# A change to a kernel

A Trainium2 kernel in Tile. Each change is traced through the code before it is run; then its result is given, and at the end why.

## The inputs

From the reference program:

~~~python
D_MODEL = 2048
BATCH = 1
SEQ = 256
DEPTH = 1
MEM_TOKENS = 256
ML_HEADS = 6
ML_DQK = 128
ML_DV = 256
ML_CONV = 4
ML_CHUNK = 64
RET_HEADS = 6
RET_DQK = 128
RET_DV = 256
RET_CHUNK = 64
XA_HEADS = 4
XA_DH = 256
ROPE_BASE = 10000.0
EPS = 1e-6
N_BRANCH = 3
ML_QK = ML_HEADS * ML_DQK
ML_V = ML_HEADS * ML_DV
RET_QK = RET_HEADS * RET_DQK
RET_V = RET_HEADS * RET_DV
XA_W = XA_HEADS * XA_DH
IN_SIZES = (ML_QK, ML_QK, ML_V, ML_V, ML_V, ML_HEADS, ML_HEADS,
            RET_QK, RET_QK, RET_V, RET_V, XA_W, XA_W, N_BRANCH * D_MODEL)
N_IN = sum(IN_SIZES)
kernel_name = "hybrid_mlstm_retention_memxattn_gated"
_drawn_inputs = setup_inputs
def setup_inputs(seed: int = 0) -> dict:
    key = jax.random.key(seed)
    ks = jax.random.split(key, 17)
    f32 = jnp.float32
    def nrm(k, shape, scale):
        return jax.random.normal(k, shape, f32) * scale
    x = nrm(ks[0], (BATCH, SEQ, D_MODEL), 1.0)
    mem = nrm(ks[1], (BATCH, MEM_TOKENS, D_MODEL), 1.0)
    positions = jnp.broadcast_to(jnp.arange(SEQ, dtype=jnp.int32), (BATCH, SEQ))
    ln_g = 1.0 + nrm(ks[2], (DEPTH, D_MODEL), 0.02)
    mem_ln_g = 1.0 + nrm(ks[3], (DEPTH, D_MODEL), 0.02)
    w_in = nrm(ks[4], (DEPTH, D_MODEL, N_IN), D_MODEL ** -0.5)
    f_off = sum(IN_SIZES[:6])
    b_in = nrm(ks[5], (DEPTH, N_IN), 0.01)
    b_in = b_in.at[:, f_off:f_off + ML_HEADS].add(jnp.linspace(3.0, 6.0, ML_HEADS, dtype=f32))
    conv_w = nrm(ks[6], (DEPTH, ML_CONV, 2 * ML_QK), ML_CONV ** -0.5)
    conv_b = nrm(ks[7], (DEPTH, 2 * ML_QK), 0.01)
    ml_hnorm_g = 1.0 + nrm(ks[8], (DEPTH, ML_V), 0.02)
    ret_hnorm_g = 1.0 + nrm(ks[9], (DEPTH, RET_V), 0.02)
    w_mem_kv = nrm(ks[10], (DEPTH, D_MODEL, 2 * XA_W), D_MODEL ** -0.5)
    w_br_ml = nrm(ks[11], (DEPTH, ML_V, D_MODEL), ML_V ** -0.5)
    w_br_ret = nrm(ks[12], (DEPTH, RET_V, D_MODEL), RET_V ** -0.5)
    w_br_xa = nrm(ks[13], (DEPTH, XA_W, D_MODEL), XA_W ** -0.5)
    w_out = nrm(ks[14], (DEPTH, D_MODEL, D_MODEL), D_MODEL ** -0.5)
    final_g = 1.0 + nrm(ks[15], (D_MODEL,), 0.02)
    return {"x": x, "mem": mem, "positions": positions, "ln_g": ln_g, "mem_ln_g": mem_ln_g,
            "w_in": w_in, "b_in": b_in, "conv_w": conv_w, "conv_b": conv_b,
            "ml_hnorm_g": ml_hnorm_g, "ret_hnorm_g": ret_hnorm_g, "w_mem_kv": w_mem_kv,
            "w_br_ml": w_br_ml, "w_br_ret": w_br_ret, "w_br_xa": w_br_xa, "w_out": w_out,
            "final_g": final_g}
def setup_inputs(seed=0):
    import zlib
    import numpy as np
    out = dict(_drawn_inputs(seed))
    spreads = {}
    factors = {'ln_g': 3.907,
     'mem_ln_g': 30.419,
     'conv_b': 64.0,
     'ml_hnorm_g': 200.0,
     'ret_hnorm_g': 135.775,
     'final_g': 20.598}
    for name, (base, spread) in spreads.items():
        noise = np.random.default_rng([zlib.crc32(name.encode()), seed]).standard_normal(out[name].shape)
        drawn = base * np.exp(spread * noise) if base else spread * noise
        out[name] = __import__('jax').numpy.asarray(drawn.astype(out[name].dtype))
    for name, factor in factors.items():
        out[name] = (out[name] * factor).astype(out[name].dtype)
    return out
~~~

## The kernel

This version passes the check below. Parts that the changes do not touch are left out, as marked.

~~~python
import numpy as np
from contextlib import ExitStack
import concourse.bass as bass
import concourse.tile as tile
from concourse import mybir
from concourse._compat import with_exitstack
F32 = mybir.dt.float32
F32R = mybir.dt.float32r
I32 = mybir.dt.int32
AF = mybir.ActivationFunctionType
ALU = mybir.AluOpType
AX = mybir.AxisListType
PSUM = bass.MemoryType.PSUM
P = 128
D = 2048
T = 256
NKT = D // P
NML = 6
NXA = 4
EPS = 1e-6
NEG = -1e30
LA = 3
NSPLIT = 4
NRAW = 3
NWARM = 10
CST_W = NKT + 48 + 12 * 3 + 1 + 64 + P + T
def _cols():
    qk, v = 768, 1536
    o_mlq = 0
    o_mlk = o_mlq + qk
    o_mlv = o_mlk + qk
    o_mlo = o_mlv + v
    o_mlz = o_mlo + v
    o_i = o_mlz + v
    o_f = o_i + 6
    o_rq = o_f + 6
    o_rk = o_rq + qk
    o_rv = o_rk + qk
    o_rz = o_rv + v
    o_xq = o_rz + v
    o_xz = o_xq + 1024
    o_g = o_xz + 1024
    def r(a, n):
        return list(range(a, a + n))
    ch = []
    for p in range(2):
        ch.append(("mk", p, "w_mem_kv", r(512 * p, 512)))
        ch.append(("mv", p, "w_mem_kv", r(1024 + 512 * p, 512)))
    for p in range(2):
        ch.append(("xq", p, "w_in", r(o_xq + 512 * p, 512)))
        ch.append(("xz", p, "w_in", r(o_xz + 512 * p, 512)))
        if p == 0:
            ch.append(("if", 0, "w_in", r(o_f, 6) + r(o_i, 6)))
    for c in range(4):
        ch.append(("g", (2, c), "w_in", r(o_g + 4096 + 512 * c, 512)))
    for c in range(4):
        ch.append(("br", (2, c), "w_br_xa", r(512 * c, 512)))
    for p in range(3):
        ch.append(("mqk", p, "w_in", r(o_mlq + 256 * p, 256) + r(o_mlk + 256 * p, 256)))
        ch.append(("mvv", p, "w_in", r(o_mlv + 512 * p, 512)))
        ch.append(("mo", p, "w_in", r(o_mlo + 512 * p, 512)))
        ch.append(("mz", p, "w_in", r(o_mlz + 512 * p, 512)))
    for c in range(4):
        ch.append(("g", (0, c), "w_in", r(o_g + 512 * c, 512)))
    for c in range(4):
        ch.append(("br", (0, c), "w_br_ml", r(512 * c, 512)))
    for p in range(3):
        ch.append(("rqk", p, "w_in", r(o_rq + 256 * p, 256) + r(o_rk + 256 * p, 256)))
        ch.append(("rvv", p, "w_in", r(o_rv + 512 * p, 512)))
        ch.append(("rz", p, "w_in", r(o_rz + 512 * p, 512)))
    for c in range(4):
        ch.append(("g", (1, c), "w_in", r(o_g + 2048 + 512 * c, 512)))
    for c in range(4):
        ch.append(("br", (1, c), "w_br_ret", r(512 * c, 512)))
    for c in range(3):
        ch.append(("out", c, "w_out", r(512 * c, 512)))
    for c in range(2):
        ch.append(("fin", c, "w_out", r(1536 + 256 * c, 256)))
    return ch
_ROWS = {"w_in": 2048, "w_mem_kv": 2048, "w_br_xa": 1024, "w_br_ml": 1536, "w_br_ret": 1536, "w_out": 2048}
class Job:
    def __init__(self, gen, deps=()):
        self.gen = gen
        self.deps = [d for d in deps if d is not None]
        self.done = False
    def ready(self):
        return all(d.done for d in self.deps)
    def step(self):
        try:
            next(self.gen)
        except StopIteration:
            self.done = True
class Background:
    def __init__(self):
        self.jobs = []
        self.turn = 0
    def add(self, gen, deps=()):
        j = Job(gen, deps)
        self.jobs.append(j)
        return j
    def step(self):
        act = [j for j in self.jobs if j.ready()][:2]
        if not act:
            return
        self.turn += 1
        j = act[self.turn % len(act)]
        j.step()
        if j.done:
            self.jobs.remove(j)
    def finish(self, jobs):
        while any(not j.done for j in jobs):
            self.step()
@with_exitstack
def body(ctx, tc, A, out):
    nc = tc.nc
    V, S, G, PE = nc.vector, nc.scalar, nc.gpsimd, nc.tensor
    sb = ctx.enter_context(tc.tile_pool(name="sb", bufs=1))
    pp = ctx.enter_context(tc.tile_pool(name="pp", bufs=1, space=PSUM))
    ctx.enter_context(tc.manual_schedule())
    names = {}
    def til(tag, shape, dt=F32, bufs=1):
        names[tag] = names.get(tag, 0) + 1
        return sb.tile(shape, dt, tag=tag, name=f"{tag}_{names[tag]}", bufs=bufs)
    def bank(tag="bg", bufs=4):
        names[tag] = names.get(tag, 0) + 1
        return pp.tile([P, 512], F32, tag=tag, name=f"{tag}_{names[tag]}", bufs=bufs)
    def stage(w=512):
        return til("st", [P, 512], bufs=4)[:, :w]
    def f32(ap):
        return ap.bitcast(F32)
    bg = Background()
    chunks = _cols()
    stream = []
    wi = 0
    aux = {6: [("ss", "mem", 0, 0)], 7: [("ss", "mem", 1, 1)], 10: [("xT", "x", 0, 0)], 11: [("xT", "x", 1, 1)],
           15: [("ss", "x", 0, 0)], 17: [("ss", "x", 1, 1)]}
    for ci, (kind, idx, wname, cols) in enumerate(chunks):
        if kind == "if":
            stream.append(("if", ci, 0))
            continue
        for kg in range(_ROWS[wname] * len(cols) // (P * D)):
            stream.append(("w", ci, kg, wi))
            wi += 1
    NS = len(stream)
    raws = {}
    halves = {}
    memG = til("memG", [P, NKT])
    S.dma_start(memG, A["mem_ln_g"])
    memraw = til("aTl", [P, NKT, T])
    ones = til("ones", [P, P])
    G.memset(ones, 1.0)
    nhalf = til("nhalf", [P, 4])
    G.memset(nhalf, -0.5)
    S.copy(til("warm", [P, 1]), ones[:, 0:1])
    wps = bank()
    for _ in range(NWARM):
        PE.matmul(wps[:, :P], lhsT=ones, rhs=ones, start=True, stop=True)
    memTh = til("mgd", [P, NKT, T], F32R)
    memTl = til("oT1", [P, NKT, T], F32R)
    scr = til("gs", [P, 16, 256])
    aux_buf = [til("oT2", [P, D]), scr[:, :8, :].rearrange("p a t -> p (a t)")]
    def dma(si):
        e = stream[si]
        t = til("raw", [P, D], bufs=NRAW)
        raws[si] = t
        if e[0] == "w" and e[3] == 6:
            nc.sync.dma_start(cst, A["cst"])
            nc.sync.dma_start(posi, A["positions"])
        if e[0] == "w" and e[3] == 20:
            bg.add(trig_job())
        if e[0] == "w" and e[3] == 40:
            nc.sync.dma_start(dret, A["dret"])
        if e[0] == "w":
            src = A["w"][e[3]]
            if si == 0:
                for k in range(4):
                    nc.sync.dma_start(memraw[:, k, :], A["memT"][:, k, :])
                    nc.sync.dma_start(t[:, k * 512:(k + 1) * 512], src[:, k * 512:(k + 1) * 512])
            elif si < NRAW:
                for k in range(2):
                    kt = 4 * si + 2 * k
                    nc.sync.dma_start(memraw[:, kt:kt + 2, :], A["memT"][:, kt:kt + 2, :])
                    nc.sync.dma_start(t[:, k * 1024:(k + 1) * 1024], src[:, k * 1024:(k + 1) * 1024])
            else:
                nc.sync.dma_start(t, src)
        elif e[0] == "if":
            nc.sync.dma_start(t, A["w_if"])
        if e[0] == "w":
            for x in aux.get(e[3], ()):
                src = A[x[1]][x[2]] if x[0] == "ss" else A["xT"][:, x[2] * D:(x[2] + 1) * D]
                nc.sync.dma_start(aux_buf[x[3]], src)
    for si in range(NRAW):
        dma(si)
    nc.sync.dma_start(memraw[:, 4 * NRAW:, :], A["memT"][:, 4 * NRAW:, :])
    cst = til("cst", [P, CST_W])
    off = [0]
    def part(w):
        off[0] += w
        return cst[:, off[0] - w:off[0]]
    xG, convw, convb = part(NKT), part(48).rearrange("p (b k) -> p b k", k=4), part(12)
    hg = {"ml_hnorm_g": part(12), "ret_hnorm_g": part(12)}
    bif, freq, ident, mask = part(1), part(64), part(P), part(T)
    posi = til("posi", [P, 2], I32)
    dret = til("dret", [P, NML, T])
    aTh = til("aTh", [P, NKT, T], F32R)
    aTl = til("aTl", [P, NKT, T], F32R)
    ssq = {n: til("ss_" + n, [P, 2]) for n in ("mem", "x")}
    rms = {n: til("r_" + n, [P, 2]) for n in ("mem", "x")}
    def split_act(h, l, src, g):
        S.activation(h, src, AF.Copy, bias=0.0, scale=g)
        V.scalar_tensor_tensor(l, src, g, f32(h), op0=ALU.mult, op1=ALU.subtract)
    def split_one(wh, wl, raw):
        S.copy(wh, raw)
        V.tensor_tensor(wl, raw, f32(wh), op=ALU.subtract)
    units, extra = [], []
    for si, e in enumerate(stream):
        if e[0] == "w":
            for x in aux.get(e[3], ()):
                extra.extend((x, i) for i in range(4 if x[0] == "xT" else 1))
        for hf in range(2):
            units.append((si, hf))
# ... lines 222 to 229 left out
        raw = raws[si]
# ... lines 231 to 250 left out
    def split_aux(e, hf):
        raw = aux_buf[e[3]]
        if e[0] == "ss":
            n, tb = e[1], e[2]
            S.activation(raw, raw, AF.Square, accum_out=ssq[n][:, tb:tb + 1])
            if tb == 1:
                V.tensor_scalar(ssq[n], ssq[n], 1.0 / D, EPS, op0=ALU.mult, op1=ALU.add)
                G.tensor_tensor(rms[n], ssq[n], nhalf[:, :2], op=ALU.pow)
        else:
            for k in range(2 * hf, 2 * hf + 2):
                kt = e[2] * 8 + k
                split_act(aTh[:, kt, :], aTl[:, kt, :], raw[:, k * T:(k + 1) * T], xG[:, kt:kt + 1])
    cosT = til("cosT", [P, 2, 64])
    sinT = til("sinT", [P, 2, 64])
    inv2pi = _inv2pi_parts()
    def trig_job():
        posf = til("posf", [P, 2])
        G.tensor_copy(posf, posi)
        ang, a1, a2, pr, fr, acc, it = (scr[:, 8 + i, :P] for i in range(7))
        a1, it = a1.bitcast(F32R), it.bitcast(I32)
        for tb in range(2):
            G.tensor_scalar(ang[:, tb * 64:(tb + 1) * 64], freq, posf[:, tb:tb + 1], None, op0=ALU.mult)
        yield
        yield
        S.copy(a1, ang)
        yield
        G.tensor_tensor(a2, ang, f32(a1), op=ALU.subtract)
        def wrap(x):
            G.tensor_copy(it, x)
            G.tensor_copy(fr, it)
            G.tensor_tensor(x, x, fr, op=ALU.subtract)
        yield
        first = True
        for c in reversed(inv2pi):
            for a in (a2, a1):
                if first:
                    G.tensor_scalar(acc, f32(a), c, None, op0=ALU.mult)
                    wrap(acc)
                    first = False
                else:
                    G.tensor_scalar(pr, f32(a), c, None, op0=ALU.mult)
                    wrap(pr)
                    G.tensor_tensor(acc, acc, pr, op=ALU.add)
                    wrap(acc)
                yield
                yield
        big = 12582912.0
        for dst, off in ((sinT, 0.0), (cosT, 0.25)):
            if off:
                yield
                G.tensor_scalar(acc, acc, off, None, op0=ALU.add)
            G.tensor_scalar(fr, acc, big, None, op0=ALU.add)
            G.tensor_scalar(fr, fr, big, None, op0=ALU.subtract)
            G.tensor_tensor(pr, acc, fr, op=ALU.subtract)
            G.tensor_scalar(pr, pr, 0.49999997, -0.49999997, op0=ALU.min, op1=ALU.max)
            yield
            yield
            S.activation(dst.rearrange("p a b -> p (a b)"), pr, AF.Sin, bias=0.0, scale=6.2831853)
        yield
    MT = til("MT", [P, T], F32R)
    sel = til("sel", [P, NML], F32R)
    cT = til("cT", [P, 2, P])
    enm = til("enm", [P, 2, NML])
    def gate_rows_job(psif):
        rows = iter([0, 1, 2, 3, 4, 5, 6, 7, 15])
        R = lambda: scr[:, next(rows), :]
        RT = R()
        G.memset(RT, 0.0)
        rb = bank()
        for tb in range(2):
            dg = stage(128)
            V.tensor_scalar(dg, ident, rms["x"][:, tb:tb + 1], None, op0=ALU.mult)
            PE.matmul(rb[:, tb * P:(tb + 1) * P], lhsT=ones, rhs=dg, start=True, stop=True)
        rbs = R()
        S.copy(rbs, rb[:, :T])
        fi = R()[:38]
        S.copy(fi, psif[64:102, :T])
        V.tensor_tensor(fi, fi, psif[:38, :T], op=ALU.add)
        V.tensor_tensor(fi, fi, rbs[:38], op=ALU.mult)
        V.tensor_scalar(fi, fi, bif[:38, 0:1], None, op0=ALU.add)
        yield
        f = fi[:6]
# ... lines 333 to 336 left out
        S.activation(e, e, AF.Exp, bias=0.0, scale=-1.0)
        u = R()[:6]
        V.tensor_scalar(u, e, 1.0, None, op0=ALU.add)
        ln = R()[:6]
        S.activation(ln, u, AF.Ln)
        V.tensor_scalar(u, u, 1.0, None, op0=ALU.subtract)
        V.tensor_tensor(e, e, u, op=ALU.subtract)
        yield
        V.tensor_tensor(ln, ln, e, op=ALU.add)
        lf = u
        V.scalar_tensor_tensor(lf, f, 0.0, ln, op0=ALU.min, op1=ALU.subtract)
        b = R()[:6]
        for tb in range(2):
            sl = slice(tb * P, (tb + 1) * P)
            V.tensor_tensor_scan(b[:, sl], ones[:6], lf[:, sl], 0.0, op0=ALU.mult, op1=ALU.add)
        a = RT[:6]
        V.tensor_tensor(a, ti, b, op=ALU.subtract)
        yield
        zero = R()
        G.memset(zero, 0.0)
        G.tensor_copy(MT, zero)
        V.tensor_tensor(sel, ident[:, 0:6], ident[:, 32:38], op=ALU.add)
        M = zero[:6]
        V.tensor_tensor_scan(M[:, :P], a[:, :P], a[:, :P], 0.0, op0=ALU.max, op1=ALU.max)
        mp = til("mp", [P, 1])[:6]
# ... lines 362 to 367 left out
        yield
        ps = bank()
        for tb in range(2):
            PE.transpose(ps[:, tb * P:(tb + 1) * P], RT[:, tb * P:(tb + 1) * P], ident)
        S.copy(cT.rearrange("p a b -> p (a b)"), ps[:, :T])
        S.activation(enm, cT[:, :, 64:70], AF.Exp)
        yield
    tr = {}
    vals = {}
    gz = {}
    jobs = {}
    outT = {}
    def evac(ps, bias, dst, r):
        V.scalar_tensor_tensor(dst, ps, r, bias, op0=ALU.mult, op1=ALU.add)
    def transposes_job(us, dst, off=0, tbs=(0, 1)):
        yield
        for tb in tbs:
            ps = bank()
            for j in range(4):
                PE.transpose(ps[:, j * P:(j + 1) * P], us[tb][:, j * P:(j + 1) * P], ident)
            S.copy(dst[:, :, off + tb * P:off + (tb + 1) * P], ps.rearrange("p (j t) -> p j t", j=4))
            yield
    def xa_core(h):
        p, hh = divmod(h, 2)
        kT, qT, v, z = tr["k", p], tr["q", p], vals["x", p], gz["x", p]
        ps = bank()
        for tb in range(2):
            for db in range(2):
# ... lines 396 to 400 left out
        V.tensor_scalar(nm, nm, 0.0625, None, op0=ALU.mult)
        pr = til("core", [P, 512], bufs=4)
        for tb in range(2):
# ... lines 404 to 407 left out
        ps = bank()
        for tb in range(2):
# ... lines 410 to 415 left out
        ps = bank()
        o = til("core", [P, 512], bufs=4)
        for tb in range(2):
# ... lines 419 to 422 left out
        for tb in range(2):
# ... lines 424 to 427 left out
    def out_transposes(o, h, g):
        ps = bank()
        for db in range(2):
            for tb in range(2):
                c = (db * 2 + tb) * P
                PE.transpose(ps[:, c:c + P], o[:, tb * T + db * P:tb * T + (db + 1) * P], ident)
        if g is None:
            hv, lv = (out_part(x, 2 * h, 2).rearrange("p a t -> p (a t)") for x in "hl")
            S.copy(hv, ps)
            V.tensor_tensor(lv, ps, f32(hv), op=ALU.subtract)
        else:
            for db in range(2):
                k = 2 * h + db
                split_act(out_part("h", k)[:, 0], out_part("l", k)[:, 0], ps[:, db * T:(db + 1) * T], g[:, k:k + 1])
        yield
    def conv_job(us, p):
        uT = til("q", [P, 4, 260])
        V.memset(uT[:, :, 0:3], 0.0)
        yield from transposes_job(us, uT, off=3)
        y = scr[:, 8:12, :]
        for j in range(4):
            blk = (0 if j < 2 else 6) + 2 * p + j % 2
            V.tensor_scalar(y[:, j, :], uT[:, j, 0:T], convw[:, blk, 0:1], convb[:, blk:blk + 1],
                            op0=ALU.mult, op1=ALU.add)
            for k in range(1, 4):
                V.scalar_tensor_tensor(y[:, j, :], uT[:, j, k:k + T], convw[:, blk, k:k + 1], y[:, j, :],
                                       op0=ALU.mult, op1=ALU.add)
            yield
        qk = til("k", [P, 4, T], bufs=2)
        S.activation(qk, y, AF.Sigmoid)
        yf, qf = y.rearrange("p a t -> p (a t)"), qk.rearrange("p a t -> p (a t)")
        G.tensor_tensor(qf, qf, yf, op=ALU.mult)
        tr["m", p] = qk
        yield
    def head_norm(ps, h, z, hh, den=None):
        st = til("bst", [P, 2, 6], bufs=2)
        mv = til("bmv", [P, 2, 2], bufs=2)
        o = til("core", [P, 512], bufs=4)
        for tb in range(2):
            V.bn_stats(st[:, tb, :], ps[tb])
            V.bn_aggr(mv[:, tb, :], st[:, tb, :])
        rs = til("rs", [P, 2], bufs=2)
        if den is not None:
            V.reciprocal(den, den)
            V.tensor_tensor(rs, mv[:, :, 1], den, op=ALU.mult)
            V.tensor_tensor(rs, rs, den, op=ALU.mult)
            V.tensor_scalar(rs, rs, EPS, None, op0=ALU.add)
        else:
            V.tensor_scalar(rs, mv[:, :, 1], EPS, None, op0=ALU.add)
        G.tensor_tensor(rs, rs, nhalf[:, :2], op=ALU.pow)
        for tb in range(2):
            V.scalar_tensor_tensor(o[:, tb * T:(tb + 1) * T], ps[tb], mv[:, tb, 0:1],
                                   z[:, tb, hh * T:(hh + 1) * T], op0=ALU.subtract, op1=ALU.mult)
        if den is not None:
            G.tensor_tensor(rs, rs, den, op=ALU.mult)
        yield
        for tb in range(2):
            S.activation(o[:, tb * T:(tb + 1) * T], o[:, tb * T:(tb + 1) * T], AF.Copy, bias=0.0,
                         scale=rs[:, tb:tb + 1])
        return o
    def ml_core(h):
        p, hh = divmod(h, 2)
        mb = bank()
        PE.matmul(mb[:, :T], lhsT=sel[:, h:h + 1].to_broadcast([P, P]), rhs=MT, start=True, stop=True)
        dm = til("core", [P, 512], bufs=4)
        V.scalar_tensor_tensor(dm[:, :T], mb[:, :T], -1.0, mask, op0=ALU.mult, op1=ALU.add)
        dd = til("core", [P, 512], bufs=4)
        S.activation(dd[:, P:2 * P], mb[:, P:T], AF.Exp, bias=cT[:, 0, 32 + h:33 + h], scale=-1.0)
        S.activation(dd[:, 0:P], dm[:, :P], AF.Exp, bias=cT[:, 0, h:h + 1])
        S.activation(dd[:, 2 * P:3 * P], dm[:, P:T], AF.Exp, bias=cT[:, 1, h:h + 1])
        yield
        qk, v, z = tr["m", p], vals["m", p], gz["m", p]
        q, k = qk[:, hh, :], qk[:, 2 + hh, :]
        s = bank()
        PE.matmul(s[:, :T], lhsT=k[:, :P], rhs=q, start=True, stop=True)
        PE.matmul(s[:, T:T + P], lhsT=k[:, P:], rhs=q[:, P:], start=True, stop=True)
        V.scalar_tensor_tensor(dd[:, :3 * P], s[:, :3 * P], float(P) ** -0.5, dd[:, :3 * P],
                               op0=ALU.mult, op1=ALU.mult)
        yield
        ps = [bank(), bank()]
        vv = [v[:, tb, hh, :] for tb in range(2)]
        PE.matmul(ps[0][:, :T + 1], lhsT=dd[:, :P], rhs=vv[0], start=True, stop=True)
        PE.matmul(ps[1][:, :T + 1], lhsT=dd[:, P:2 * P], rhs=vv[0], start=True, stop=False)
        PE.matmul(ps[1][:, :T + 1], lhsT=dd[:, 2 * P:3 * P], rhs=vv[1], start=False, stop=True)
        den = til("den", [P, 2], bufs=2)
        for tb in range(2):
            pd = ps[tb][:, T:T + 1]
            V.tensor_tensor(den[:, tb:tb + 1], pd, enm[:, tb, h:h + 1], op=ALU.max)
            V.scalar_tensor_tensor(den[:, tb:tb + 1], pd, -1.0, den[:, tb:tb + 1], op0=ALU.mult, op1=ALU.max)
        o = yield from head_norm([p[:, :T] for p in ps], h, z, hh, den)
        yield
        yield from out_transposes(o, h, hg["ml_hnorm_g"])
    def rope_job(us, p):
        cs = [[t[:, tb, None, :].to_broadcast([P, 8, 64]) for t in (cosT, sinT)] for tb in range(2)]
        rot = []
        for tb in range(2):
            u = us[tb].rearrange("p (g d) -> p g d", d=64)
            a, b = til("core", [P, 512], bufs=4), til("core", [P, 512], bufs=4)
            av, bv = (x.rearrange("p (g d) -> p g d", d=64) for x in (a, b))
            V.tensor_tensor(av, u, cs[tb][0], op=ALU.mult)
            V.tensor_tensor(bv, u, cs[tb][1], op=ALU.mult)
            y = us[tb].rearrange("p (g e d) -> p g e d", e=2, d=64)
            av = a.rearrange("p (g e d) -> p g e d", e=2, d=64)
            bv = b.rearrange("p (g e d) -> p g e d", e=2, d=64)
            V.tensor_tensor(y[:, :, 0, :], av[:, :, 0, :], bv[:, :, 1, :], op=ALU.subtract)
            V.tensor_tensor(y[:, :, 1, :], bv[:, :, 0, :], av[:, :, 1, :], op=ALU.add)
            yield
        qk = til("k", [P, 4, T], bufs=2)
        tr["r", p] = qk
        yield from transposes_job(us, qk)
    def ret_core(h):
        p, hh = divmod(h, 2)
        qk, v, z = tr["r", p], vals["r", p], gz["r", p]
        q, k = qk[:, hh, :], qk[:, 2 + hh, :]
        s = bank()
        PE.matmul(s[:, :T], lhsT=k[:, :P], rhs=q, start=True, stop=True)
        PE.matmul(s[:, T:T + P], lhsT=k[:, P:], rhs=q[:, P:], start=True, stop=True)
        dd = til("core", [P, 512], bufs=4)
        V.tensor_tensor(dd[:, :T], s[:, :T], dret[:, h, :], op=ALU.mult)
        V.tensor_tensor(dd[:, T:T + P], s[:, T:T + P], dret[:, h, :P], op=ALU.mult)
        yield
        ps = bank()
        vv = [v[:, tb, hh * T:(hh + 1) * T] for tb in range(2)]
        PE.matmul(ps[:, :T], lhsT=dd[:, :P], rhs=vv[0], start=True, stop=True)
        PE.matmul(ps[:, T:], lhsT=dd[:, P:2 * P], rhs=vv[0], start=True, stop=False)
        PE.matmul(ps[:, T:], lhsT=dd[:, 2 * P:3 * P], rhs=vv[1], start=False, stop=True)
        o = yield from head_norm([ps[:, :T], ps[:, T:]], h, z, hh)
        yield
        yield from out_transposes(o, h, hg["ret_hnorm_g"])
    gs = {}
    merged = [None]
    bigy = {}
    st_out = til("ssy", [P, 2, 5])
    def silu_into(dst, ps, bias, r, extra=None):
        zu = stage()
        evac(ps, bias, zu, r)
        S.activation(dst, zu, AF.Sigmoid)
        G.tensor_tensor(dst, dst, zu, op=ALU.mult)
        if extra is not None:
            G.tensor_tensor(dst, dst, extra, op=ALU.mult)
    def sigmoid_job(t):
        yield
        S.activation(t, t, AF.Sigmoid)
    def new_outT():
        outT[0], outT[1] = til("oT1", [P, NKT, T], F32R), til("oT2", [P, 8, T], F32R)
    def out_part(x, k, n=1):
        k += 12 * (x == "l")
        return outT[0][:, k:k + n] if k < NKT else outT[1][:, k - NKT:k - NKT + n]
    def merge_job(c, us):
        yield
        ps = [bank(), bank()]
        for j in range(4):
            for tb in range(2):
                PE.transpose(ps[j // 2][:, (j % 2) * T + tb * P:(j % 2) * T + (tb + 1) * P],
                             us[tb][:, j * P:(j + 1) * P], ident)
        for i in range(2):
            h = outT["mh"][:, 4 * c + 2 * i:4 * c + 2 * i + 2, :].rearrange("p a t -> p (a t)")
            l = outT["ml"][:, 4 * c + 2 * i:4 * c + 2 * i + 2, :].rearrange("p a t -> p (a t)")
            S.copy(h, ps[i])
            V.tensor_tensor(l, ps[i], f32(h), op=ALU.subtract)
        yield
    core_jobs = {"x": [], "m": [], "r": []}
    mjobs = []
    def finish(ci, ps, bias, tbs=(0, 1)):
        kind, idx, _, _ = chunks[ci]
        r = rms["x"]
        if kind == "mk":
            us = [stage(), stage()]
            for tb in range(2):
                S.activation(us[tb], ps[tb], AF.Copy, bias=0.0, scale=rms["mem"][:, tb:tb + 1])
            tr["k", idx] = til("k", [P, 4, T], bufs=2)
            jobs["k", idx] = bg.add(transposes_job(us, tr["k", idx]))
        elif kind == "mv":
            vals["x", idx] = til("v", [P, 2, 512], bufs=2)
            for tb in range(2):
                S.activation(vals["x", idx][:, tb, :], ps[tb], AF.Copy, bias=0.0,
                             scale=rms["mem"][:, tb:tb + 1])
        elif kind in ("xq", "mqk", "rqk"):
            us = [stage(), stage()]
            for tb in range(2):
                evac(ps[tb], bias, us[tb], r[:, tb:tb + 1])
            if kind == "xq":
                tr["q", idx] = til("q", [P, 4, 260])[:, :, :T]
                jobs["q", idx] = bg.add(transposes_job(us, tr["q", idx]))
            elif kind == "mqk":
                jobs["m", idx] = bg.add(conv_job(us, idx))
            else:
                jobs["r", idx] = bg.add(rope_job(us, idx))
        elif kind == "mvv":
            v = til("v", [P, 2, 2, T + 1], bufs=2)
            vals["m", idx] = v
            G.memset(v[:, :, :, T:T + 1], 1.0)
            for tb in range(2):
                V.scalar_tensor_tensor(v[:, tb, :, :T], ps[tb].rearrange("p (a d) -> p a d", a=2), r[:, tb:tb + 1],
                                       bias.rearrange("p (a d) -> p a d", a=2), op0=ALU.mult, op1=ALU.add)
        elif kind == "rvv":
            v = til("v", [P, 2, 512], bufs=2)
            vals["r", idx] = v
            for tb in range(2):
                evac(ps[tb], bias, v[:, tb, :], r[:, tb:tb + 1])
        elif kind == "mo":
            t = til("gz", [P, 2, 512], bufs=2)
            gz["o", idx] = t
            for tb in range(2):
                evac(ps[tb], bias, t[:, tb, :], r[:, tb:tb + 1])
                S.activation(t[:, tb, :], t[:, tb, :], AF.Sigmoid)
        elif kind in ("xz", "mz", "rz"):
            n = kind[0]
            if idx == 0:
                new_outT()
            t = til("gz", [P, 2, 512], bufs=2)
            gz[n, idx] = t
            for tb in range(2):
                silu_into(t[:, tb, :], ps[tb], bias, r[:, tb:tb + 1],
                          gz["o", idx][:, tb, :] if n == "m" else None)
            core, deps = {"x": (xa_core, [("k", idx), ("q", idx)]), "m": (ml_core, [("m", idx), ("rows",)]),
                          "r": (ret_core, [("r", idx)])}[n]
            for hh in range(2):
                core_jobs[n].append(bg.add(core(2 * idx + hh), [jobs[d] for d in deps]))
        elif kind == "g":
            b, c = idx
            if b == 2:
                if c == 0:
                    merged[0] = til("mgd", [P, 4, 2, 512])
                t = merged[0][:, c]
            else:
                if c == 0:
                    if b == 0:
                        bg.finish([jobs["m", i] for i in range(3)])
                    gs[b] = til("gs", [P, 4, 2, 512])
                t = gs[b][:, c]
            gs[b, c] = t
            for tb in range(2):
                evac(ps[tb], bias, t[:, tb, :], r[:, tb:tb + 1])
            jobs["g", b, c] = bg.add(sigmoid_job(t))
        elif kind == "br":
            b, c = idx
            bg.finish([jobs["g", b, c]])
            m = merged[0]
            t = gs[b, c]
            for tb in range(2):
                V.tensor_tensor(t[:, tb, :], t[:, tb, :], ps[tb], op=ALU.mult)
            if b != 2:
                for tb in range(2):
                    e = G if b == 0 else V
                    e.tensor_tensor(m[:, c, tb, :], m[:, c, tb, :], t[:, tb, :], op=ALU.add)
            if b == 1:
                mjobs.append(bg.add(merge_job(c, [m[:, c, 0, :], m[:, c, 1, :]])))
        else:
            W = len(chunks[ci][3])
            c0 = chunks[ci][3][0]
            n = idx if kind == "out" else 3 + idx
            x, g = bigy["x"], bigy["g"]
            for tb in tbs:
                y = x[:, tb, c0:c0 + W]
                V.tensor_tensor(y, y, ps[tb][:, :W], op=ALU.add)
                S.activation(stage(W), y, AF.Square, accum_out=st_out[:, tb, n:n + 1])
                if n < 4:
                    G.tensor_tensor(y, y, g[:, c0:c0 + W], op=ALU.mult)
# ... lines 687 to 703 left out
    def load_bias(ci):
        kind = chunks[ci][0]
        if chunks[ci][2] != "w_in" or kind == "if":
            bias_of[ci] = None
            return
        t = til("bias", [P, 512], bufs=2)
        nc.sync.dma_start(t, bass.AP(tensor=A["bias"].tensor, offset=A["bias"].offset + nbias[0] * 512,
                                     ap=[[0, P], [1, 512]]))
        nbias[0] += 1
        bias_of[ci] = t
    def products(i, u):
# ... lines 715 to 717 left out
        kind, idx, wname, cols = chunks[ci]
        wh, wl = halves.pop(u)
        if e[0] == "if":
# ... lines 721 to 723 left out
            for k in range(8):
                kt = hf * 8 + k
                a = wh[:, k * P:(k + 1) * P]
                PE.matmul(ps[:, :T], lhsT=a, rhs=aTh[:, kt, :], start=kt == 0, stop=False)
                PE.matmul(ps[:, :T], lhsT=a, rhs=aTl[:, kt, :], start=False, stop=kt == NKT - 1)
            if hf == 1:
                jobs["rows",] = bg.add(gate_rows_job(ps))
            return
        nk = _ROWS[wname] // P
        W = len(cols)
        nu = 1024 // W
        k0 = (e[2] * 2 + hf) * nu
        if k0 == 0:
            if wname.startswith("w_br"):
                bg.finish(core_jobs[{"w_br_xa": "x", "w_br_ml": "m", "w_br_ret": "r"}[wname]])
            psums[ci] = [bank("d0", 2), bank("d1", 2)]
            if kind == "out" and idx == 0:
                bigy["x"] = til("gs", [P, 2, D])
                bigy["g"] = til("oT2", [P, D])
                for tb in range(2):
                    S.dma_start(bigy["x"][:, tb], A["x"][tb])
                S.dma_start(bigy["g"], bass.AP(tensor=A["final_g"].tensor, offset=A["final_g"].offset, ap=[[0, P], [1, D]]))
            if kind == "br" and idx == (1, 0):
                outT["mh"] = til("aTh", [P, NKT, T], F32R)
                outT["ml"] = til("aTl", [P, NKT, T], F32R)
        if kind == "out" and idx == 0 and k0 % 4 == 0:
            bg.finish([mjobs[k0 // 4]])
        if wname == "w_mem_kv":
            sh, sl = memTh, memTl
        elif wname == "w_in":
            sh, sl = aTh, aTl
        elif wname == "w_out":
            sh, sl = outT["mh"], outT["ml"]
        else:
            sh = sl = None
        def run(kts, tbs):
            for kt, a, b in kts:
                for tb in tbs:
                    ps = psums[ci][tb][:, :W]
                    t = slice(tb * P, (tb + 1) * P)
                    if sh is None:
                        h, l = out_part("h", kt)[:, 0, t], out_part("l", kt)[:, 0, t]
                    else:
                        h, l = sh[:, kt, t], sl[:, kt, t]
                    PE.matmul(ps, lhsT=h, rhs=a, start=kt == 0, stop=False)
                    PE.matmul(ps, lhsT=h, rhs=b, start=False, stop=False)
                    PE.matmul(ps, lhsT=l, rhs=a, start=False, stop=kt == nk - 1)
# ... lines 771 to 817 left out
def _host(inputs):
    a = {k: np.asarray(v) for k, v in inputs.items()}
    d = {}
    mats = {"w_in": a["w_in"][0], "w_mem_kv": a["w_mem_kv"][0], "w_br_xa": a["w_br_xa"][0],
            "w_br_ml": a["w_br_ml"][0], "w_br_ret": a["w_br_ret"][0], "w_out": a["w_out"][0]}
    tiles, bias = [], []
    for kind, idx, wname, cols in _cols():
        w = mats[wname]
        if kind == "if":
            z = np.zeros((D, P), np.float32)
            z[:, 0:6] = w[:, cols[:6]]
            z[:, 32:38] = w[:, cols[6:]]
            d["w_if"] = z.reshape(NKT, P, P).transpose(1, 0, 2).reshape(P, D)
            b = np.zeros((P, 1), np.float32)
            b[0:6, 0] = a["b_in"][0][cols[:6]]
            b[32:38, 0] = a["b_in"][0][cols[6:]]
            d["b_if"] = b
            continue
        n = len(cols)
        t = w[:, cols].reshape(-1, D // n, P, n).transpose(0, 2, 1, 3).reshape(-1, P, D)
        tiles.append(t)
        if wname == "w_in":
            bias.append(a["b_in"][0][cols])
    d["w"] = np.concatenate(tiles, 0)
    d["bias"] = np.stack(bias, 0)
    def cols_first(v):
        return v.reshape(-1, P).T
    for n in ("x", "mem"):
        t = a[n][0]
        d[n] = t.reshape(2, P, D)
        tt = t.T.reshape(NKT, P, T).transpose(1, 0, 2)
        d[n + "T"] = tt.reshape(P, NKT * T) if n == "x" else tt
    d["mem_ln_g"] = cols_first(a["mem_ln_g"][0])
    d["final_g"] = a["final_g"]
    d["positions"] = a["positions"].reshape(2, P).T
    s, t = np.arange(P)[:, None], np.arange(T)[None, :]
    m = np.where(s <= t[:, :P], 0.0, NEG).astype(np.float32)
    lg = np.log(1.0 - 2.0 ** (-5.0 - np.arange(6))).astype(np.float32).astype(np.float64)
    d["dret"] = np.where(s[:, None] <= t[None], np.exp((t - s)[:, None, :] * lg[None, :, None]) * P ** -0.5,
                         0.0).astype(np.float32)
    freq = (10000.0 ** (-np.arange(64) / 64.0)).astype(np.float32)
    d["cst"] = np.concatenate(
        [cols_first(a["ln_g"][0]), a["conv_w"][0].T.reshape(12, P, 4).transpose(1, 0, 2).reshape(P, 48),
         cols_first(a["conv_b"][0]), cols_first(a["ml_hnorm_g"][0]), cols_first(a["ret_hnorm_g"][0]),
         d.pop("b_if"), np.tile(freq, (P, 1)), np.eye(P, dtype=np.float32), m, m], 1)
    return {k: np.ascontiguousarray(v) for k, v in d.items()}
def _build(host):
    import concourse.bacc as bacc
    nc = bacc.Bacc("TRN2", target_bir_lowering=False, num_devices=1)
    A, arrays = {}, {}
    for n, v in host.items():
        arrays[f"in_{n}_dram"] = v
        A[n] = nc.dram_tensor(f"in_{n}_dram", v.shape, mybir.dt.from_np(v.dtype), kind="ExternalInput").ap()
    out = nc.dram_tensor("out_0_dram", (1, T, D), F32, kind="ExternalOutput").ap()
    with tile.TileContext(nc) as tc:
        body(tc, A, out[0])
    return nc, arrays
def kernel(**inputs):
    from concourse.bass_utils import run_bass_kernel_spmd
    nc, arrays = _build(_host(inputs))
    r = run_bass_kernel_spmd(nc, [arrays], core_ids=[0])
    return r.results[0]["out_0_dram"]
~~~

## The check

Each version is built for the chip and then run in the instruction-level simulator with its race detector on. The run must end, and the outputs must be finite and agree with the reference within bounds. A version can fail by a data race, a semaphore race, a deadlock, NaN or inf, wrong values, a read of memory that it has not written, or a refusal by the build. The simulator fills memory that was never written with NaN and refuses most reads of bytes that still belong to an earlier tile. Tile gives a tile its slot at its first write; tiles of one tag take their slots in the order in which the code first writes them, while other ready work may be reordered; a deadlock over slots is found when the kernel is built.

## Change 1, to the kernel above

~~~diff
--- before.py
+++ after.py
@@ -23,7 +23,7 @@
 NSPLIT = 4
 NRAW = 3
 NWARM = 10
-CST_W = NKT + 48 + 12 * 3 + 1 + 64 + P + T
+CST_W = NKT + 48 + 12 * 3 + 1 + 64 + P + P
 def _cols():
     qk, v = 768, 1536
     o_mlq = 0
@@ -43,6 +43,12 @@
     def r(a, n):
         return list(range(a, a + n))
     ch = []
+    def branch(b, wname):
+        for kind, c in (("g", 0), ("g", 1), ("g", 2), ("br", 0), ("g", 3), ("br", 1), ("br", 2), ("br", 3)):
+            if kind == "g":
+                ch.append(("g", (b, c), "w_in", r(o_g + 2048 * b + 512 * c, 512)))
+            else:
+                ch.append(("br", (b, c), wname, r(512 * c, 512)))
     for p in range(2):
         ch.append(("mk", p, "w_mem_kv", r(512 * p, 512)))
         ch.append(("mv", p, "w_mem_kv", r(1024 + 512 * p, 512)))
@@ -51,27 +57,18 @@
         ch.append(("xz", p, "w_in", r(o_xz + 512 * p, 512)))
         if p == 0:
             ch.append(("if", 0, "w_in", r(o_f, 6) + r(o_i, 6)))
-    for c in range(4):
-        ch.append(("g", (2, c), "w_in", r(o_g + 4096 + 512 * c, 512)))
-    for c in range(4):
-        ch.append(("br", (2, c), "w_br_xa", r(512 * c, 512)))
+    branch(2, "w_br_xa")
     for p in range(3):
         ch.append(("mqk", p, "w_in", r(o_mlq + 256 * p, 256) + r(o_mlk + 256 * p, 256)))
         ch.append(("mvv", p, "w_in", r(o_mlv + 512 * p, 512)))
         ch.append(("mo", p, "w_in", r(o_mlo + 512 * p, 512)))
         ch.append(("mz", p, "w_in", r(o_mlz + 512 * p, 512)))
-    for c in range(4):
-        ch.append(("g", (0, c), "w_in", r(o_g + 512 * c, 512)))
-    for c in range(4):
-        ch.append(("br", (0, c), "w_br_ml", r(512 * c, 512)))
+    branch(0, "w_br_ml")
     for p in range(3):
         ch.append(("rqk", p, "w_in", r(o_rq + 256 * p, 256) + r(o_rk + 256 * p, 256)))
         ch.append(("rvv", p, "w_in", r(o_rv + 512 * p, 512)))
         ch.append(("rz", p, "w_in", r(o_rz + 512 * p, 512)))
-    for c in range(4):
-        ch.append(("g", (1, c), "w_in", r(o_g + 2048 + 512 * c, 512)))
-    for c in range(4):
-        ch.append(("br", (1, c), "w_br_ret", r(512 * c, 512)))
+    branch(1, "w_br_ret")
     for c in range(3):
         ch.append(("out", c, "w_out", r(512 * c, 512)))
     for c in range(2):
@@ -129,6 +126,7 @@
     def f32(ap):
         return ap.bitcast(F32)
     bg = Background()
+    jobs = {}
     chunks = _cols()
     stream = []
     wi = 0
@@ -157,7 +155,7 @@
         PE.matmul(wps[:, :P], lhsT=ones, rhs=ones, start=True, stop=True)
     memTh = til("mgd", [P, NKT, T], F32R)
     memTl = til("oT1", [P, NKT, T], F32R)
-    scr = til("gs", [P, 16, 256])
+    scr = til("gs", [P, 12, 256])
     aux_buf = [til("oT2", [P, D]), scr[:, :8, :].rearrange("p a t -> p (a t)")]
     def dma(si):
         e = stream[si]
@@ -167,9 +165,7 @@
             nc.sync.dma_start(cst, A["cst"])
             nc.sync.dma_start(posi, A["positions"])
         if e[0] == "w" and e[3] == 20:
-            bg.add(trig_job())
-        if e[0] == "w" and e[3] == 40:
-            nc.sync.dma_start(dret, A["dret"])
+            jobs["trig",] = bg.add(trig_job())
         if e[0] == "w":
             src = A["w"][e[3]]
             if si == 0:
@@ -199,9 +195,9 @@
         return cst[:, off[0] - w:off[0]]
     xG, convw, convb = part(NKT), part(48).rearrange("p (b k) -> p b k", k=4), part(12)
     hg = {"ml_hnorm_g": part(12), "ret_hnorm_g": part(12)}
-    bif, freq, ident, mask = part(1), part(64), part(P), part(T)
+    bif, freq, ident, mask = part(1), part(64), part(P), part(P)
     posi = til("posi", [P, 2], I32)
-    dret = til("dret", [P, NML, T])
+    dret = [None]
     aTh = til("aTh", [P, NKT, T], F32R)
     aTl = til("aTl", [P, NKT, T], F32R)
     ssq = {n: til("ss_" + n, [P, 2]) for n in ("mem", "x")}
@@ -266,7 +262,8 @@
     def trig_job():
         posf = til("posf", [P, 2])
         G.tensor_copy(posf, posi)
-        ang, a1, a2, pr, fr, acc, it = (scr[:, 8 + i, :P] for i in range(7))
+        ang, a1, a2, pr, fr, acc, it = (
+            scr[:, 8 + i // 2, (i % 2) * P:(i % 2 + 1) * P] for i in range(7))
         a1, it = a1.bitcast(F32R), it.bitcast(I32)
         for tb in range(2):
             G.tensor_scalar(ang[:, tb * 64:(tb + 1) * 64], freq, posf[:, tb:tb + 1], None, op0=ALU.mult)
@@ -312,7 +309,7 @@
     cT = til("cT", [P, 2, P])
     enm = til("enm", [P, 2, NML])
     def gate_rows_job(psif):
-        rows = iter([0, 1, 2, 3, 4, 5, 6, 7, 15])
+        rows = iter(range(8))
         R = lambda: scr[:, next(rows), :]
         RT = R()
         G.memset(RT, 0.0)
@@ -352,7 +349,7 @@
         a = RT[:6]
         V.tensor_tensor(a, ti, b, op=ALU.subtract)
         yield
-        zero = R()
+        zero = rbs
         G.memset(zero, 0.0)
         G.tensor_copy(MT, zero)
         V.tensor_tensor(sel, ident[:, 0:6], ident[:, 32:38], op=ALU.add)
@@ -375,7 +372,6 @@
     tr = {}
     vals = {}
     gz = {}
-    jobs = {}
     outT = {}
     def evac(ps, bias, dst, r):
         V.scalar_tensor_tensor(dst, ps, r, bias, op0=ALU.mult, op1=ALU.add)
@@ -485,12 +481,26 @@
             S.activation(o[:, tb * T:(tb + 1) * T], o[:, tb * T:(tb + 1) * T], AF.Copy, bias=0.0,
                          scale=rs[:, tb:tb + 1])
         return o
+    def split_weights(w):
+        h, l = til("ph", [P, 3 * P], F32R, bufs=2), til("pl", [P, 3 * P], F32R, bufs=2)
+        split_one(h, l, w[:, :3 * P])
+        return h, l
+    def weighted_values(ps, pw, v, hh):
+        vh, vl = v
+        n = vh.shape[-1]
+        for tb, blocks in ((0, [(0, 0)]), (1, [(1, 0), (2, 1)])):
+            for i, (c, s) in enumerate(blocks):
+                h, l = (x[:, c * P:(c + 1) * P] for x in pw)
+                PE.matmul(ps[tb][:, :n], lhsT=h, rhs=vh[:, s, hh, :], start=i == 0, stop=False)
+                PE.matmul(ps[tb][:, :T], lhsT=h, rhs=vl[:, s, hh, :], start=False, stop=False)
+                PE.matmul(ps[tb][:, :n], lhsT=l, rhs=vh[:, s, hh, :], start=False, stop=i == len(blocks) - 1)
     def ml_core(h):
         p, hh = divmod(h, 2)
         mb = bank()
         PE.matmul(mb[:, :T], lhsT=sel[:, h:h + 1].to_broadcast([P, P]), rhs=MT, start=True, stop=True)
         dm = til("core", [P, 512], bufs=4)
-        V.scalar_tensor_tensor(dm[:, :T], mb[:, :T], -1.0, mask, op0=ALU.mult, op1=ALU.add)
+        V.scalar_tensor_tensor(dm[:, :T].rearrange("p (a t) -> p a t", a=2), mb[:, :T].rearrange("p (a t) -> p a t", a=2),
+                               -1.0, mask[:, None, :].to_broadcast([P, 2, P]), op0=ALU.mult, op1=ALU.add)
         dd = til("core", [P, 512], bufs=4)
         S.activation(dd[:, P:2 * P], mb[:, P:T], AF.Exp, bias=cT[:, 0, 32 + h:33 + h], scale=-1.0)
         S.activation(dd[:, 0:P], dm[:, :P], AF.Exp, bias=cT[:, 0, h:h + 1])
@@ -503,12 +513,10 @@
         PE.matmul(s[:, T:T + P], lhsT=k[:, P:], rhs=q[:, P:], start=True, stop=True)
         V.scalar_tensor_tensor(dd[:, :3 * P], s[:, :3 * P], float(P) ** -0.5, dd[:, :3 * P],
                                op0=ALU.mult, op1=ALU.mult)
+        pw = split_weights(dd)
         yield
         ps = [bank(), bank()]
-        vv = [v[:, tb, hh, :] for tb in range(2)]
-        PE.matmul(ps[0][:, :T + 1], lhsT=dd[:, :P], rhs=vv[0], start=True, stop=True)
-        PE.matmul(ps[1][:, :T + 1], lhsT=dd[:, P:2 * P], rhs=vv[0], start=True, stop=False)
-        PE.matmul(ps[1][:, :T + 1], lhsT=dd[:, 2 * P:3 * P], rhs=vv[1], start=False, stop=True)
+        weighted_values(ps, pw, v, hh)
         den = til("den", [P, 2], bufs=2)
         for tb in range(2):
             pd = ps[tb][:, T:T + 1]
@@ -543,15 +551,13 @@
         PE.matmul(s[:, :T], lhsT=k[:, :P], rhs=q, start=True, stop=True)
         PE.matmul(s[:, T:T + P], lhsT=k[:, P:], rhs=q[:, P:], start=True, stop=True)
         dd = til("core", [P, 512], bufs=4)
-        V.tensor_tensor(dd[:, :T], s[:, :T], dret[:, h, :], op=ALU.mult)
-        V.tensor_tensor(dd[:, T:T + P], s[:, T:T + P], dret[:, h, :P], op=ALU.mult)
-        yield
-        ps = bank()
-        vv = [v[:, tb, hh * T:(hh + 1) * T] for tb in range(2)]
-        PE.matmul(ps[:, :T], lhsT=dd[:, :P], rhs=vv[0], start=True, stop=True)
-        PE.matmul(ps[:, T:], lhsT=dd[:, P:2 * P], rhs=vv[0], start=True, stop=False)
-        PE.matmul(ps[:, T:], lhsT=dd[:, 2 * P:3 * P], rhs=vv[1], start=False, stop=True)
-        o = yield from head_norm([ps[:, :T], ps[:, T:]], h, z, hh)
+        V.tensor_tensor(dd[:, :T], s[:, :T], dret[0][:, h, :], op=ALU.mult)
+        V.tensor_tensor(dd[:, T:T + P], s[:, T:T + P], dret[0][:, h, :P], op=ALU.mult)
+        pw = split_weights(dd)
+        yield
+        ps = [bank(), bank()]
+        weighted_values(ps, pw, v, hh)
+        o = yield from head_norm([p[:, :T] for p in ps], h, z, hh)
         yield
         yield from out_transposes(o, h, hg["ret_hnorm_g"])
     gs = {}
@@ -610,21 +616,21 @@
                 tr["q", idx] = til("q", [P, 4, 260])[:, :, :T]
                 jobs["q", idx] = bg.add(transposes_job(us, tr["q", idx]))
             elif kind == "mqk":
-                jobs["m", idx] = bg.add(conv_job(us, idx))
+                jobs["m", idx] = bg.add(conv_job(us, idx), [jobs["trig",]])
             else:
                 jobs["r", idx] = bg.add(rope_job(us, idx))
-        elif kind == "mvv":
-            v = til("v", [P, 2, 2, T + 1], bufs=2)
-            vals["m", idx] = v
-            G.memset(v[:, :, :, T:T + 1], 1.0)
-            for tb in range(2):
-                V.scalar_tensor_tensor(v[:, tb, :, :T], ps[tb].rearrange("p (a d) -> p a d", a=2), r[:, tb:tb + 1],
-                                       bias.rearrange("p (a d) -> p a d", a=2), op0=ALU.mult, op1=ALU.add)
-        elif kind == "rvv":
-            v = til("v", [P, 2, 512], bufs=2)
-            vals["r", idx] = v
-            for tb in range(2):
-                evac(ps[tb], bias, v[:, tb, :], r[:, tb:tb + 1])
+        elif kind in ("mvv", "rvv"):
+            n = kind[0]
+            bg.finish(core_jobs[n])
+            w = T + 2 if n == "m" else T
+            vh, vl = til("v", [P, 2, 2, w], F32R, bufs=2), til("vl", [P, 2, 2, T], F32R)
+            vals[n, idx] = vh, vl
+            if n == "m":
+                G.tensor_copy(vh[:, :, :, T:], ones[:, :8].rearrange("p (a b c) -> p a b c", a=2, b=2))
+            for tb in range(2):
+                u = stage()
+                evac(ps[tb], bias, u, r[:, tb:tb + 1])
+                split_one(vh[:, tb, :, :T], vl[:, tb], u.rearrange("p (a d) -> p a d", a=2))
         elif kind == "mo":
             t = til("gz", [P, 2, 512], bufs=2)
             gz["o", idx] = t
@@ -654,8 +660,10 @@
                 if c == 0:
                     if b == 0:
                         bg.finish([jobs["m", i] for i in range(3)])
-                    gs[b] = til("gs", [P, 4, 2, 512])
-                t = gs[b][:, c]
+                        dret[0] = til("q", [P, NML, T])
+                        nc.sync.dma_start(dret[0], A["dret"])
+                    gs[b] = til("gs", [P, 3, 2, 512])
+                t = gs[b][:, c % 3]
             gs[b, c] = t
             for tb in range(2):
                 evac(ps[tb], bias, t[:, tb, :], r[:, tb:tb + 1])
@@ -737,15 +745,16 @@
             if wname.startswith("w_br"):
                 bg.finish(core_jobs[{"w_br_xa": "x", "w_br_ml": "m", "w_br_ret": "r"}[wname]])
             psums[ci] = [bank("d0", 2), bank("d1", 2)]
-            if kind == "out" and idx == 0:
-                bigy["x"] = til("gs", [P, 2, D])
-                bigy["g"] = til("oT2", [P, D])
-                for tb in range(2):
-                    S.dma_start(bigy["x"][:, tb], A["x"][tb])
-                S.dma_start(bigy["g"], bass.AP(tensor=A["final_g"].tensor, offset=A["final_g"].offset, ap=[[0, P], [1, D]]))
             if kind == "br" and idx == (1, 0):
                 outT["mh"] = til("aTh", [P, NKT, T], F32R)
                 outT["ml"] = til("aTl", [P, NKT, T], F32R)
+        if kind == "out" and idx == 0 and k0 == 8:
+            bigy["x"] = til("oT1", [P, 2, D])
+            bigy["g"] = til("oT2", [P, D])
+            for tb in range(2):
+                nc.sync.dma_start(bigy["x"][:, tb], A["x"][tb])
+            nc.sync.dma_start(bigy["g"], bass.AP(tensor=A["final_g"].tensor, offset=A["final_g"].offset,
+                                                 ap=[[0, P], [1, D]]))
         if kind == "out" and idx == 0 and k0 % 4 == 0:
             bg.finish([mjobs[k0 // 4]])
         if wname == "w_mem_kv":
@@ -859,7 +868,7 @@
     d["cst"] = np.concatenate(
         [cols_first(a["ln_g"][0]), a["conv_w"][0].T.reshape(12, P, 4).transpose(1, 0, 2).reshape(P, 48),
          cols_first(a["conv_b"][0]), cols_first(a["ml_hnorm_g"][0]), cols_first(a["ret_hnorm_g"][0]),
-         d.pop("b_if"), np.tile(freq, (P, 1)), np.eye(P, dtype=np.float32), m, m], 1)
+         d.pop("b_if"), np.tile(freq, (P, 1)), np.eye(P, dtype=np.float32), m], 1)
     return {k: np.ascontiguousarray(v) for k, v in d.items()}
 def _build(host):
     import concourse.bacc as bacc
~~~

### Trace

1. The diff in order.
   - `CST_W` loses T−P = 128 columns, and the second `m` leaves `cst` on the host.
   - `branch` reorders the chunks of each branch to g0, g1, g2, br0, g3, br1, br2, br3.
   - `jobs` is created earlier.
   - `scr` (tag `gs`) goes from 16 rows to 12.
   - The trig job is recorded in `jobs` and the early load of `dret` goes.
   - `mask` becomes P wide and `dret` becomes a holder.
   - The trig scratch is packed in half rows; the gate rows use 8 rows, with `zero = rbs`.
   - `split_weights` (tags `ph`, `pl`) and `weighted_values` are new.
   - `ml_core` and `ret_core` use them, and `ret_core` takes two banks.
   - `conv_job` depends on trig.
   - `mvv`/`rvv` write split values in `v` and `vl`, after finishing that kind's cores.
   - `dret` takes tag `q`.
   - `gs[b]` has 3 sections, indexed `c % 3`.
   - `bigy` moves to `oT1`/`oT2` at k0 == 8, on the sync queue.

2. Constants. New width 16+48+36+1+64+128+128 = 421. The parts are 16, 48, 12, 12, 12, 1, 64, 128, 128, also 421. The host concatenates the same. `ml_core` broadcasts `mask` over two halves, both of which used `m` before. This agrees.

3. Does the trig scratch fit in 12 rows? Items 0 to 6 fall in row 8 low and high, 9 low and high, 10 low and high, 11 low. They are distinct and 128 wide. `conv_job` writes rows 8:12, and now waits in the job list for trig, added at tile 20. `mqk` comes after tile 24, so the key exists.

4. Gate rows. The old iterator had nine entries and passed, so at most nine calls were made. One (`zero = R()`) is removed, leaving at most eight for `range(8)`. The last printed read of `rbs` is the multiply into `fi`, ahead of the memset. Lines 333-336 and 362-367 are left out; a read of `rbs` there cannot be checked.

5. Space. Removed: 512 in `cst`, 4096 in `gs`, 6144 of `dret`, total 10752. Added: 1984 in `q`, 0 in `v` after padding to 32 bytes, 4096 in `vl`, 6144 in `ph`/`pl`, total 12224. Net growth is 1472 bytes. The printed tags sum to about 177.8 thousand bytes of the roughly 212992 usable per the Trainium skill's SBUF page; the buffers of `split` are left out, so the total cannot be formed.

6. Value products. `vh` is [P,2,2,258] for m, so `ps[tb][:, :258]` stays in one 512-column bank. tb 0 runs three matmuls, the first with start. tb 1 runs six, with start only at i = 0 and its first matmul covers all 258 columns. Each group has a bank of its own, so no start clears another group's bits. Column 256 is hi times ones plus lo times ones, the row sum. Sound.

7. Is `vl` with one slot overwritten while a core needs it? At `mvv` p=1, `bg.finish(core_jobs["m"])` emits cores 0 and 1 wholly before the new `vl` is written. Their deps `("m",0)` and rows are runnable. At p=0 the list is empty. The same for r. `stage()` now turns faster: `mqk` takes A, B, `mvv` C, D, `mz` A, B; the convolution's transposes have two whole chunks of units to be emitted.

8. `dret` in `q`: allocated after all three conv jobs are finished, loaded once, read in `ret_core`, and no later `q` tile exists. The DMA's wait is on already emitted readers.

9. `gs[b]` with three sections. g3 writes section 0 after br0's finish has emitted its multiply and add on that section, so the tracked write-after-read orders it. br0's `bg.finish([jobs["g", b, 0]])` precedes. Branch 2 has four sections in `mgd`. No collision.

10. Reordering against `aTh`/`aTl`. These tags have bufs=1. For branch 1 the new order is g(1,0), g(1,1), g(1,2), br(1,0), g(1,3), br(1,1), and so on. At br(1,0), k0 == 0, the code runs `outT["mh"] = til("aTh", ...)` and `outT["ml"] = til("aTl", ...)`. The call takes no slot; the first write does. Who writes first? `finish` for br(1,0) does `mjobs.append(bg.add(merge_job(c, ...)))` with c = 0. After one bare yield, that job transposes and issues `S.copy(h, ps[i])` into the new `aTh` tile, then `V.tensor_tensor(l, ...)` into the new `aTl`.

11. Who still reads the old ones? g(1,3) is a `w_in` chunk: `sh, sl = aTh, aTl`, the original tiles. It has 2048·512/(128·2048) = 4 raw tiles, thus 8 half units of 2 kt each, kt 0 to 15, all but the first emitted after br(1,0)'s finish. In the old order every g(1,c) stood ahead of br(1,0), so no reader of the old tiles followed the allocation. The diff moves one reader behind and leaves the allocation in place.

12. Is the merge job held back past g(1,3)? It is added with no deps. `Background.step` takes the first two ready jobs. At br(1,0) all r cores are finished, and the sigmoid jobs of g(1,1) and g(1,2) are short, so merge is at or near the front. The loop that calls `bg.step` lies in left-out lines 771-817; the background work can only interleave with g(1,3)'s products if it steps there, and the merge needs about two turns against the 7 units of g(1,3) that follow. The only printed late hold, `bg.finish([mjobs[k0 // 4]])`, forces completion; it delays nothing.

13. The resulting wait. The schedule is manual, so queues follow the code. `S.copy(h, ps[i])` needs the `aTh` slot, which is released only after all accessors of the old tile, g(1,3)'s later matmuls included. ScalarE is a strict FIFO by the Trainium skill's PSUM page, and `split_one` puts `S.copy(wh, raw)` for the following weight halves on that same queue behind the blocked copy. Those matmuls need the halves. ScalarE waits for TensorE, TensorE for ScalarE: a cycle over a slot, met at build. Even if some halves were split ahead, g(1,3) has 8 units, more than the lookahead constants of 3 and 4 suggest, and its evacuation follows too.

14. `bigy` at k0 == 8: `oT1`'s last reader is br(1,3), already emitted, and the first use of `x` is the finish of out 0. Closed.

15. Weighing. Values, banks, `dret`, `gs` and scratch close. The early reuse of `aTh`/`aTl` by the first merge, ahead of g(1,3)'s reads, does not close. The forecast is a slot deadlock found when building; if the slot were handed over instead, the stale read of an earlier tile would be the alternative.

Verdict before the run: it deadlocks (chance of passing: 6 in 100).

### Result

The version deadlocked.

~~~text
DeadlockException: Deadlock detected!
Tile raw_190_8115 (needed by I-8116, InstDMACopy from kernel.py::181) is waiting for a slot of tag 'raw' of pool 'sb' (bufs=3); all of that tag's slots are held by raw_187_7993, raw_188_8027, raw_189_8061.
Tile aTh_2_7956 (needed by I-8107, InstTensorCopy from kernel.py::592) is waiting for a slot of tag 'aTh' of pool 'sb' (bufs=1); all of that tag's slots are held by aTh_1_109.
If the tiles on a line above must be live at the same time, raise bufs= for their tag or give some of them another tag.
  line 886, in kernel: nc, arrays = _build(_host(inputs))
  line 881, in _build: with tile.TileContext(nc) as tc:
~~~

## Trying a fix

Steps 10 to 13 found this. `aTh_2_7956` is the merge destination, held off by `aTh_1_109`. By chunk count, `raw_187` and `raw_188` belong to g(1,3), `raw_189` and `raw_190` to br(1,1). Merge 0 must be queued only after g(1,3), while the three-section `gs` order stays.

~~~diff
--- before.py
+++ after.py
@@ -680,6 +680,7 @@
                     e = G if b == 0 else V
                     e.tensor_tensor(m[:, c, tb, :], m[:, c, tb, :], t[:, tb, :], op=ALU.add)
-            if b == 1:
-                mjobs.append(bg.add(merge_job(c, [m[:, c, 0, :], m[:, c, 1, :]])))
+            if b == 1 and c > 0:
+                for i in ((0, 1) if c == 1 else (c,)):
+                    mjobs.append(bg.add(merge_job(i, [m[:, i, 0, :], m[:, i, 1, :]])))
         else:
             W = len(chunks[ci][3])
~~~

At br(1,1)'s finish every g(1,3) matmul and the split feeding it is already emitted, so the first write of the new `aTh` and `aTl` waits on nothing behind it. `mjobs` still holds four entries in order, and section 0 of `merged` stays intact meanwhile. No tile is added. The remaining risk is what the deadlock hid: a left-out read of `rbs`, or the late `bigy` loads. These look less likely than a pass. Chance of passing: 84 in 100.

The patched version passed the check.

The run confirms that queuing merge 0 at br(1,1)'s finish lets the build and the simulated check pass; the patched version was not run on a chip. The patch cures the fault and keeps the change. It gives up overlap of merge 0 with br(1,1)'s products. "must be queued only after g(1,3)" is too strong: a job queued earlier but held until then also works. Another place is the k0 == 0 branch of `products` for br(1,1).

## Why change 1 failed

Tile passes a slot on only after every accessor of the old tile, and under a manual schedule an engine queue follows the emitted order. A first write that stands ahead of a reader of the old tile therefore waits for it, and if work that this reader needs stands behind the write on the same queue, neither can proceed. Before the change all four g(1,c) chunks stood before br(1,0), so no reader of the old `aTh` or `aTl` was left. That the weight splits behind the merge copy on ScalarE are what closes the cycle is likely: the message shows that copy waiting and three `raw` slots still held, two of them by tiles of g(1,3), but not what stands in the queue.

On a chip. The build stops while the instructions are being ordered, so no program exists and nothing reaches a chip.

The trace in hindsight. Steps 10 to 13 decided it, and they hold. Step 12 rested on the unseen lines 771-817 for when background work steps; the result bears out that the merge copy came ahead of the end of g(1,3)'s work. Step 4 rested on left-out gate rows, and steps 7 and 9 lean on finish order that is partly unseen. The patched version leaves those lines unchanged, and its pass supports steps 4, 7, 8, 9 and 14 in the simulator. It also shows that the tiles fit, where step 5 could form no total.

To carry over. When work chunks are reordered around a tile tag with one slot, list every accessor of the old tile and check that all are issued before the first write of the new one, or that neither they nor anything they need stands behind that write on the same queue, including writes made by background jobs added in between.
